# A change to a kernel

A Trainium2 kernel in Tile. Each change is traced through the code before it is run; then its result is given, and at the end why.

## The inputs

From the reference program:

~~~python
D_MODEL = 1024
BATCH = 1
SEQ = 256
DEPTH = 4
GRID_W = 64
CTX_LEN = 256
N_MIXERS = 4
BLOCK = 128
EPS = 1e-6
ROPE_BASE = 10000.0
ADALN_CHUNKS = 6
ATT_HEADS = 16
ATT_KV_HEADS = 4
ATT_GROUP = ATT_HEADS // ATT_KV_HEADS
ATT_HEAD_DIM = D_MODEL // ATT_HEADS
ATT_IN_DIM = (ATT_HEADS + 2 * ATT_KV_HEADS) * ATT_HEAD_DIM
WINDOW = 128
SSM_D_INNER = 2 * D_MODEL
SSM_HEAD_DIM = 64
SSM_HEADS = SSM_D_INNER // SSM_HEAD_DIM
SSM_GROUPS = 4
SSM_HPG = SSM_HEADS // SSM_GROUPS
SSM_STATE = 128
SSM_CONV = 5
SSM_CONV_DIM = SSM_D_INNER + 2 * SSM_GROUPS * SSM_STATE
SSM_IN_DIM = SSM_D_INNER + SSM_CONV_DIM + 2 * SSM_HEADS
ML_HEADS = 8
ML_QK_DIM = D_MODEL // (2 * ML_HEADS)
ML_V_DIM = D_MODEL // ML_HEADS
ML_IN_DIM = 2 * ML_HEADS * ML_QK_DIM + 2 * ML_HEADS * ML_V_DIM + 4 * ML_HEADS
MLA_HEADS = 16
MLA_Q_RANK = D_MODEL // 4
MLA_KV_RANK = D_MODEL // 4
MLA_NOPE = 64
MLA_ROPE = 32
MLA_V = 64
MLA_IN_DIM = MLA_Q_RANK + MLA_KV_RANK + MLA_ROPE
MOE_GROUPS = 4
~~~

The reference program's inputs, by name, type and shape:

~~~text
x: float32 [1, 256, 1024]
c: float32 [1, 1024]
ctx: float32 [1, 256, 1024]
c_ctx: float32 [1024]
norm1_g: float32 [4, 1024]
norm2_g: float32 [4, 1024]
w_mod: float32 [4, 1024, 6144]
b_mod: float32 [4, 6144]
moe_w_group: float32 [4, 1024, 4]
moe_b_group: float32 [4, 4]
moe_w_expert: float32 [4, 1024, 16]
moe_b_expert: float32 [4, 16]
moe_w_gate: float32 [4, 16, 1024, 256]
moe_w_up: float32 [4, 16, 1024, 256]
moe_w_down: float32 [4, 16, 256, 1024]
attn_w_in: float32 [1, 1024, 1536]
attn_sink: float32 [1, 16]
attn_w_out: float32 [1, 1024, 1024]
ssm_w_in: float32 [1, 1024, 5184]
ssm_conv_w: float32 [1, 5, 3072]
ssm_conv_b: float32 [1, 3072]
ssm_dt_bias: float32 [1, 2, 32]
ssm_a_log: float32 [1, 2, 32]
ssm_d: float32 [1, 2, 32]
ssm_norm_g: float32 [1, 2048]
ssm_w_out: float32 [1, 2048, 1024]
mlstm_w_in: float32 [1, 1024, 3104]
mlstm_gate_b: float32 [1, 4, 8]
mlstm_norm_g: float32 [1, 1024]
mlstm_w_out: float32 [1, 1024, 1024]
mla_w_in: float32 [1, 1024, 544]
mla_q_norm_g: float32 [1, 256]
mla_w_q_up: float32 [1, 256, 1536]
mla_kv_norm_g: float32 [1, 256]
mla_w_kv_up: float32 [1, 256, 2048]
mla_w_out: float32 [1, 1024, 1024]
final_norm_g: float32 [1024]
~~~

## The kernel

This version passes the check below. Parts that the changes do not touch are left out, as marked.

~~~python
from collections import deque
from contextlib import ExitStack
import concourse.bass as bass
import concourse.tile as tile
from concourse import mybir
F32 = mybir.dt.float32
F32R = mybir.dt.float32r
BF = mybir.dt.bfloat16
I32 = mybir.dt.int32
AF = mybir.ActivationFunctionType
OP = mybir.AluOpType
AX = mybir.AxisListType
PSUM = bass.MemoryType.PSUM
DRAM = bass.MemoryType.DRAM
D = 1024
EPS = 1e-6
NEG = -1.0e30
TINY = 1.0e-37
class Trunk:
    def __init__(self, ctx, tc, I, K, out, slots=128, opts=None):
        self.ctx, self.tc, self.nc, self.I, self.K, self.out = ctx, tc, tc.nc, I, K, out
        self.o = dict(ring=4, wl=9, manual=False, stop=None)
        self.o.update(opts or {})
        self.C = slots
        self.fq = deque()
    def setup(self):
        ctx, tc, nc, o = self.ctx, self.tc, self.nc, self.o
        self.const = ctx.enter_context(tc.tile_pool(name="const", bufs=1))
        self.S = ctx.enter_context(tc.tile_pool(name="small", bufs=4))
        self.H = ctx.enter_context(tc.tile_pool(name="stream", bufs=1))
        self.P = ctx.enter_context(tc.tile_pool(name="psum", bufs=1, space=PSUM))
        self.DR = ctx.enter_context(tc.tile_pool(name="dram", bufs=1, space=DRAM))
        if o["manual"]:
            ctx.enter_context(tc.manual_schedule())
        I, K = self.I, self.K
        self.X = [self.const.tile([128, D], F32, name=f"x{t}") for t in range(4)]
        cc = self.const.tile([128, 2, 8], F32, name="cc")
# ... lines 38 to 40 left out
        ij = self.const.tile([128, 128], F32, name="vrows", bufs=2)
        nc.gpsimd.iota(ij, pattern=[[1, 128]], base=0, channel_multiplier=-1,
                       allow_small_or_imprecise_dtypes=True)
        def mask(op, dt, name):
            m = self.const.tile([128, 128], dt, name=name)
            nc.vector.tensor_scalar(m, ij, 0.0, None, op0=op)
            return m
# ... lines 48 to 52 left out
        self.onesb = self.const.tile([128, 128], BF, name="onesb")
        nc.vector.memset(self.onesb, 1.0)
        self.onesf = self.const.tile([128, 128], F32, name="onesf")
        nc.vector.memset(self.onesf, 1.0)
        self.mhalf = self.const.tile([128, 1], F32, name="mhalf")
        nc.gpsimd.memset(self.mhalf, -0.5)
        self.mjle = self.const.tile([128, 128], BF, name="mjle")
        nc.vector.tensor_scalar(self.mjle, ij, 0.0, NEG, op0=OP.is_gt, op1=OP.mult)
        self.mjge = self.const.tile([128, 128], BF, name="mjge")
        nc.vector.tensor_scalar(self.mjge, ij, 0.0, NEG, op0=OP.is_lt, op1=OP.mult)
        th = self.const.tile([128, 2, 8], F32, name="cth")
        nc.scalar.activation(th, cc, AF.Tanh, scale=0.5)
        nc.vector.tensor_scalar(th, th, 0.5, 0.5, op0=OP.mult, op1=OP.add)
        self.cs = self.const.tile([128, 8, 32], F32, name="cs")
# ... lines 67 to 69 left out
        self.slot = self.const.tile([128, 128], BF, name="slot")
        nc.gpsimd.iota(self.slot, pattern=[[1, 128]], base=0, channel_multiplier=0,
                       allow_small_or_imprecise_dtypes=True)
        self.thr = self.const.tile([128, 4, 4], F32, name="thr")
# ... lines 74 to 76 left out
        self.tokv = self.const.tile([128, 4, 2, 3], BF, name="tokv")
# ... lines 78 to 81 left out
        self.odd = self.const.tile([128, 8, 2], F32, name="odd")
        nc.gpsimd.iota(self.odd, pattern=[[0, 8], [64, 2]], base=0, channel_multiplier=0,
                       allow_small_or_imprecise_dtypes=True)
        self.rb = self.const.tile([128, 4, 20], F32, name="rb")
        nc.gpsimd.dma_start(self.rb[:, :, 0:4], I["moe_b_group"].unsqueeze(0).to_broadcast([128, 4, 4]))
        nc.gpsimd.dma_start(self.rb[:, :, 4:20], I["moe_b_expert"].unsqueeze(0).to_broadcast([128, 4, 16]))
        self.flag = self.const.tile([128, 1], F32, name="flag")
        nc.vector.memset(self.flag, float(self.o.get("force", 0)))
        gr = self.const.tile([128, 128], F32, name="vrows", bufs=2)[:32]
        nc.scalar.dma_start(gr, I["norm1_g"].rearrange("i (j p) -> (i j) p", p=128))
        ps = self.P.tile([128, 512], F32, name="tr", bufs=2)
        nc.tensor.transpose(ps[:, :32], gr, self.ident[:32, :32])
        self.n1 = self.const.tile([128, 4, 8], F32, name="n1")
        nc.vector.tensor_copy(self.n1, ps[:, :32].rearrange("p (i j) -> p i j", j=8))
    def vectors(self):
# ... lines 97 to 99 left out
        T = lambda nm, shape: self.const.tile(shape, F32, name=nm)
        self.cw, self.ng, self.dsk = T("cw", [128, 144]), T("ng", [128, 16]), T("dskip", [128, 16])
        r0, r1 = (self.const.tile([128, 128], F32, name="vrows", bufs=2)[:n] for n in (120, 44))
# ... lines 103 to 135 left out
    def load_x(self):
        for t in range(4):
            src = self.I["ctx"] if t < 2 else self.I["x"]
            self.nc.scalar.dma_start(self.X[t], src[0, (t % 2) * 128:(t % 2 + 1) * 128, :])
    def wload(self, src, shape):
        t = self.H.tile([128, 2048], F32, name="w", bufs=self.o["ring"])
        n = 1
        for s in shape[1:]:
            n *= s
        v = t[:, :n]
        if len(shape) == 3:
            v = v.rearrange("p (a b) -> p a b", b=shape[2])
        self.nc.sync.dma_start(v, src)
        return v
    def pool(self, name, side="left"):
        return self.tc.tile_pool(name=name, bufs=1, reuse_waits="tile", side=side)
    def acc(self):
        return self.P.tile([128, 512], F32, name="acc", bufs=3)
    def tr(self):
        return self.P.tile([128, 512], F32, name="tr", bufs=2)
    def core(self):
        return self.P.tile([128, 512], F32, name="core", bufs=2)
    def split(self, pool, w, shape, name="split", bufs=3):
        hi = pool.tile(shape, F32R, name=name + "_hi", bufs=bufs)
        lo = pool.tile(shape, F32R, name=name + "_lo", bufs=bufs)
        self.nc.scalar.activation(hi, w, AF.Copy)
        self.nc.vector.tensor_sub(lo, w, hi)
        return hi, lo
    def mm3(self, ps, a, b, start, stop):
        mm = self.nc.tensor.matmul
        mm(ps, a[0], b[0], start=start, stop=False)
        mm(ps, a[0], b[1], start=False, stop=False)
        mm(ps, a[1], b[0], start=False, stop=stop)
    def mod_round(self, i, r):
        nc, I = self.nc, self.I
        st = {}
        def step(j):
            if j == 0:
                st["ps"] = self.P.tile([128, 512], F32, name="wm", bufs=1)
                st["b"] = (self.const if r == 2 else self.lay).tile([128, 512], F32, name=f"mod{r}", bufs=1)
# ... lines 176 to 186 left out
        def fin():
            m = st["b"]
            nc.vector.tensor_add(m, st["ps"], m)
            if r == 0:
# ... lines 191 to 193 left out
                A = self.S.tile([128, 2, 8], F32, name="A1", bufs=2)
                B = self.S.tile([128, 2, 8], F32, name="B1", bufs=2)
# ... lines 196 to 204 left out
            if r == 2:
                n2 = self.lay.tile([128, 512], F32, name="mod0")[:64]
# ... lines 207 to 210 left out
            lat = (self.const if r == 2 else self.lay).tile([128, 512], F32, name=f"lat{r}", bufs=1)
# ... lines 212 to 216 left out
    def mod_rows(self, pool, name, r, k):
        rows = []
        for s in range(2):
            d = pool.tile([128, D], F32, name=f"{name}{s}")
            for h in range(2):
                g = 32 * (2 * k + h)
                self.nc.gpsimd.partition_broadcast(d[:, h * 512:(h + 1) * 512], self.mod[r][s][g:g + 1, :])
            rows.append(d)
        return rows
    def fill(self, n=1):
        for _ in range(n):
            if self.fq:
                self.fq.popleft()()
    def drain(self):
        while self.fq:
            self.fq.popleft()()
    def rstd(self, x, junk, n=D):
        nc = self.nc
        ss = self.S.tile([128, 1], F32, name="ss")
        nc.scalar.activation(junk, x, AF.Square, accum_out=ss)
        v = self.S.tile([128, 1], F32, name="var")
        nc.vector.tensor_scalar(v, ss, 1.0 / n, EPS, op0=OP.mult, op1=OP.add)
        r = self.S.tile([128, 1], F32, name="rstd")
        self.last_pow = nc.gpsimd.tensor_tensor(r, v, self.mhalf, op=OP.pow)
        return r
    def norm1(self, pool, hpool=None):
        nc = self.nc
        hpool = hpool or pool
        self.hhi = [hpool.tile([128, 2, 512], F32R, name=f"hhi{q}") for q in range(4)]
        self.hlo = [hpool.tile([128, 2, 512], F32R, name=f"hlo{q}") for q in range(4)]
        for t in range(4):
            s = t // 2
            xn = pool.tile([128, D], F32, name="xn", bufs=2)
            r = self.rstd(self.X[t], xn)
            nc.vector.tensor_scalar(xn, self.X[t], r, None, op0=OP.mult)
            for h in range(2):
# ... lines 253 to 256 left out
                hf = pool.tile([128, 4, 128], F32, name="hf", bufs=2)
# ... lines 258 to 273 left out
    def h(self, j, c0=0, c1=512):
        return self.hhi[j // 2][:, j % 2, c0:c1], self.hlo[j // 2][:, j % 2, c0:c1]
    def wcols(self, w, c0, n, k0=0, kn=8):
        return [self.wload(w[(k0 + q) * 128:(k0 + q + 4) * 128, c0:c0 + n].rearrange("(j p) n -> p j n", p=128),
                           [128, 4, n]) for q in range(0, kn, 4)]
    def blk(self, pool, tiles, c, n=256, **kw):
        r = []
        for v in tiles:
            hi, lo = self.split(pool, v[:, :, c:c + n], [128, 4, n], **kw)
            r += [(hi[:, j, :], lo[:, j, :]) for j in range(4)]
        return r
    def blocks(self, pool, w, c0, n, k0=0, kn=8, **kw):
        for a in range(0, n, 512):
            m = min(512, n - a)
            tiles = self.wcols(w, c0 + a, m, k0, kn)
            for b in range(0, m, 256):
                yield (a + b) // 256, self.blk(pool, tiles, b, **kw)
    def rows_proj(self, ps, W, t):
        for j in range(8):
            self.mm3(ps, self.h(j, t * 128, (t + 1) * 128), W[j], j == 0, j == 7)
    def residual(self, pool, ps, t, c0, scale=None, last=False, bufs=2):
        nc = self.nc
        tmp = pool.tile([128, 512], F32, name="restmp", bufs=bufs)
        g = self.g1[t // 2][:, c0:c0 + 512]
        if scale is None:
            nc.vector.tensor_mul(tmp, ps, g)
        else:
            nc.vector.scalar_tensor_tensor(tmp, ps, scale, g, op0=OP.mult, op1=OP.mult)
        x = self.X[t][:, c0:c0 + 512]
        (nc.vector if last else nc.gpsimd).tensor_add(x, x, tmp)
    def out_proj(self, pool, w, lhs, tiles, k0=0, nk=8, scale=None, name="wo", bufs=5, kc=2, rb=2):
        nc = self.nc
        for nb in range(2):
            W = []
            for v in self.wcols(w, nb * 512, 512, k0, nk):
                for q in range(0, 4, kc):
                    hi, lo = (pool.tile([128, kc, 512], F32R, name=name + n, bufs=bufs) for n in "hl")
# ... lines 311 to 318 left out
    def route(self, pool, keep, i, tiles, C, dense=False):
        nc, I, T = self.nc, self.I, len(tiles)
        n = T * 128
        wr = pool.tile([128, 8, 96], F32, name="wr")
# ... lines 323 to 325 left out
        hd = None if dense else self.DR.tile([n, D], F32, name=f"hd{i}")
        hT = []
        pr = self.core()
        for ti, t in enumerate(tiles):
            s = t // 2
            h2 = pool.tile([128, D], F32, name="h2", bufs=4)
# ... lines 332 to 336 left out
            hT.append(pool.tile([128, 8, 128], F32, name="h2T", bufs=4 if dense else 2))
# ... lines 338 to 348 left out
        S = lambda nm, shape, dt=F32: pool.tile([128, *shape], dt, name=nm)
# ... lines 350 to 352 left out
        def ranks(v, m, nm):
            d = S(nm + "d", [m, 4, 4])
            nc.vector.tensor_tensor(d, v.unsqueeze(2).to_broadcast([128, m, 4, 4]),
                                    v.unsqueeze(3).to_broadcast([128, m, 4, 4]), op=OP.subtract)
            nc.vector.tensor_tensor(d, d, self.thr.unsqueeze(1).to_broadcast([128, m, 4, 4]), op=OP.is_ge)
            r = S(nm + "r", [m, 4])
            nc.vector.tensor_reduce(r, d, axis=AX.X, op=OP.add)
            return r
        G = lg[:, :, 0:4]
# ... lines 362 to 374 left out
        def weights():
# ... lines 376 to 381 left out
            v = S("pickv", [T, 2, 16])
            nc.vector.tensor_mul(v, a12, lg[:, :, 4:20].unsqueeze(2).to_broadcast([128, T, 2, 16]))
            m = S("pickm", [T, 2])
            nc.vector.tensor_reduce(m, v, axis=AX.X, op=OP.add)
            w = keep.tile([128, 2, T], F32, name="pickw")
            self.w1, self.w2 = w[:, 0, :], w[:, 1, :]
            nc.vector.tensor_sub(self.w2, m[:, :, 1], m[:, :, 0])
            nc.scalar.activation(self.w2, self.w2, AF.Exp)
            nc.vector.scalar_tensor_tensor(den, self.w2, 1.0, den, op0=OP.add, op1=OP.mult)
            nc.vector.reciprocal(self.w1, den)
            nc.vector.tensor_mul(self.w2, self.w2, self.w1)
        if dense:
# ... lines 394 to 396 left out
            for k, w in enumerate((self.w1, self.w2)):
                nc.vector.tensor_mul(a12[:, :, k, :], a12[:, :, k, :], w.unsqueeze(2).to_broadcast([128, T, 16]))
            nc.vector.tensor_add(self.comb, a12[:, :, 0, :], a12[:, :, 1, :])
            return
# ... lines 401 to 408 left out
        U = 16 // par
        ev = S("ev", [T * 2, U, 3], BF)
        au = a12.rearrange("p t k e -> p (t k) e")
        if par == 2:
            av = S("av", [T * 2, U])
            nc.vector.tensor_reduce(av, au.rearrange("p t (u q) -> p t u q", q=2), axis=AX.X, op=OP.add)
            au = av
        nc.vector.tensor_mul(ev, au.unsqueeze(3).to_broadcast([128, T * 2, U, 3]),
                             self.tokv[:, :T].rearrange("p t k c -> p (t k) c").unsqueeze(2).to_broadcast([128, T * 2, U, 3]))
        place = pp[:, :16 * T].rearrange("p (t e) -> p t e", e=16)
        if par == 2:
            far = S("far", [T, 16])
            nc.vector.tensor_scalar(far, place, float(C), 200.0, op0=OP.is_ge, op1=OP.mult)
            nc.vector.tensor_add(far, far, self.odd.rearrange("p a b -> p (a b)").unsqueeze(1).to_broadcast([128, T, 16]))
            nc.vector.tensor_add(far, far, place)
            place = far
        pk = S("pk", [T, 2, 16])
        nc.vector.tensor_mul(pk, a12, place.unsqueeze(2).to_broadcast([128, T, 2, 16]))
        ps = S("ps", [T * 2])
        nc.vector.tensor_reduce(ps, pk.rearrange("p t k e -> p (t k) e"), axis=AX.X, op=OP.add)
        oh = S("oh", [T * 2, 128], BF)
        for q in range(0, T * 2, 4):
            nc.vector.tensor_tensor(oh[:, q:q + 4], self.slot.unsqueeze(1).to_broadcast([128, 4, 128]),
                                    ps[:, q:q + 4].unsqueeze(2).to_broadcast([128, 4, 128]), op=OP.is_equal)
        pl = self.core()
        for q in range(T * 2):
# ... lines 435 to 440 left out
        self.gi, self.si = (keep.tile([128, U], I32, name=k) for k in ("gi", "si"))
# ... lines 442 to 450 left out
    def experts_dense(self, pool, i, tiles):
        nc, I = self.nc, self.I
        acc = [pool.tile([128, D], F32, name=f"dacc{ti}") for ti in range(len(tiles))]
# ... lines 454 to 477 left out
    def gated(self, pool, pg):
        nc = self.nc
        a = pool.tile([128, 256], F32, name="act", bufs=2)
        nc.scalar.activation(a, pg[:, :256], AF.Tanh, scale=0.5)
        nc.vector.scalar_tensor_tensor(a, a, 1.0, pg[:, :256], op0=OP.add, op1=OP.mult)
        nc.vector.scalar_tensor_tensor(a, a, 0.5, pg[:, 256:], op0=OP.mult, op1=OP.mult)
        return a
    def act_T(self, pool, a, split=False):
# ... lines 486 to 490 left out
        if split:
            ah, al = (pool.tile([128, 2, 128], F32R, name="actT" + k, bufs=2) for k in "hl")
# ... lines 493 to 495 left out
        aT = pool.tile([128, 2, 128], F32, name="actT", bufs=2)
        nc.scalar.activation(aT, v, AF.Copy)
        return aT
    def eload(self, src):
        pool, name, bufs = self.rings[self.ne % len(self.rings)]
        self.ne += 1
        t = pool.tile([128, 2048], F32, name=name, bufs=bufs)
        self.nc.sync.dma_start(t, src)
        return t
    def expert_weights(self, i, e):
        I = self.I
        return (self.eload(I["moe_w_gate"][i, e].rearrange("(p j) f -> p (j f)", j=8)),
                self.eload(I["moe_w_up"][i, e].rearrange("(p j) f -> p (j f)", j=8)),
                self.eload(I["moe_w_down"][i, e].rearrange("(p j) d -> p (j d)", j=2)))
    def experts(self, pool, i, tiles, C, yd):
# ... lines 511 to 513 left out
        xgs = [pool.tile([128, D], F32, name=f"xg{k}") for k in range(2)]
# ... lines 515 to 517 left out
        def lo_part(lo, v, hi):
            cnt[0] += 1
            (nc.gpsimd if cnt[0] % 4 == 0 else nc.vector).tensor_sub(lo, v, hi)
        def chunk(parts):
            hi = pool.tile([128, 2, 512], F32R, name="ehi", bufs=4)
            lo = pool.tile([128, 2, 512], F32R, name="elo", bufs=4)
            for k, v in enumerate(parts):
                nc.scalar.activation(hi[:, k, :], v, AF.Copy)
                lo_part(lo[:, k, :], v, hi[:, k, :])
            return hi, lo
        def fetch(u):
# ... lines 529 to 532 left out
            if par == 1:
                x = [pool.tile([128, 8, 128], F32R, name="xT" + k, bufs=2) for k in "hl"]
            else:
                x = pool.tile([128, 8, 128], F32, name="xT", bufs=2)
# ... lines 537 to 567 left out
        def down(u, wd, a):
# ... lines 569 to 582 left out
            y = pool.tile([128, D], F32, name="y", bufs=2)
# ... lines 584 to 588 left out
        U = 16 // par
# ... lines 590 to 597 left out
    def combine(self, yd, tiles):
        nc = self.nc
        for ti, t in enumerate(tiles):
            y = self.wload(yd[ti * 256:(ti + 1) * 256, :].rearrange("(p k) d -> p k d", k=2), [128, 2, D])
            ya, yb = y[:, 0, :], y[:, 1, :]
            nc.scalar.activation(ya, ya, AF.Copy, scale=self.w1[:, ti:ti + 1])
            nc.vector.scalar_tensor_tensor(ya, yb, self.w2[:, ti:ti + 1], ya, op0=OP.mult, op1=OP.add)
            nc.vector.tensor_mul(ya, ya, self.g2[t // 2])
            x = self.X[t]
            nc.gpsimd.tensor_add(x[:, :384], x[:, :384], ya[:, :384])
            nc.vector.tensor_add(x[:, 384:], x[:, 384:], ya[:, 384:])
    def attn(self):
        nc, I, K = self.nc, self.I, self.K
        w_in = I["attn_w_in"][0]
        with ExitStack() as right, ExitStack() as left:
            pa = right.enter_context(self.pool("a_core", "right"))
            kz = [pa.tile([128, 2, 512], F32, name=f"kz{a}") for a in range(2)]
            vr = pa.tile([128, 4, 256], F32, name="vr")
            qT = [[pa.tile([128, 2, 512], F32, name=f"qT{a}{g}") for g in range(2)] for a in range(2)]
# ... lines 617 to 631 left out
    def attn_proj(self, pool, w_in, kz, vr, qT):
        nc, I, K = self.nc, self.I, self.K
        cosd = pool.tile([128, 2, 64], F32, name="cosd")
        sind = pool.tile([128, 2, 64], F32, name="sind")
        nc.gpsimd.dma_start(cosd, K["rope64_cos"].rearrange("(t p) d -> p t d", p=128))
        nc.gpsimd.dma_start(sind, K["rope64_sin"].rearrange("(t p) d -> p t d", p=128))
        def rope(dst, src, t, nh):
            if t < 2:
                nc.scalar.activation(dst, src, AF.Copy)
                return
            c = cosd[:, t - 2, :].unsqueeze(1).to_broadcast([128, nh, 64])
            m = pool.tile([128, nh, 64], F32, name="ropetmp", bufs=2)
            nc.vector.tensor_mul(m, src, c)
            for h in range(2):
                sn = sind[:, t - 2, h * 32:(h + 1) * 32].unsqueeze(1).to_broadcast([128, nh, 32])
                nc.vector.tensor_mul(dst[:, :, h * 32:(h + 1) * 32], src[:, :, (1 - h) * 32:(2 - h) * 32], sn)
            nc.vector.tensor_add(dst, dst, m)
        self.norm1(pool)
        heads = lambda v: v.rearrange("p (h d) -> p h d", d=64)
        for nb, W in self.blocks(pool, w_in, D, 512):
            for t in range(4):
# ... lines 653 to 658 left out
                kr = pool.tile([128, 256], F32, name="kr", bufs=2)
# ... lines 660 to 668 left out
        for kv, W in self.blocks(pool, w_in, 0, D):
            if kv % 2 == 0:
                qrs = [pool.tile([128, 4, 2, 64], F32, name=f"qr{t}") for t in range(4)]
# ... lines 672 to 690 left out
    def attn_core(self, pool, pout, kz, vr, qT):
        nc, I = self.nc, self.I
        sink = pool.tile([128, 16], F32, name="sink")
        nc.gpsimd.dma_start(sink, I["attn_sink"][0:1, :].to_broadcast([128, 16]))
        nsink = pool.tile([128, 16], F32, name="nsink")
        nc.vector.tensor_scalar(nsink, sink, -1.0, None, op0=OP.mult)
        ohi = [pout.tile([128, 2, 512], F32R, name=f"ohi{v}") for v in range(4)]
        olo = [pout.tile([128, 2, 512], F32R, name=f"olo{v}") for v in range(4)]
        for t in range(4):
            nk = 2 if t < 2 else 4
            tok = slice(t * 128, (t + 1) * 128)
            for kv in range(4):
                PT = [pool.tile([128, 2, 4, 128], F32, name="PT", bufs=4) for _ in range(nk // 2)]
                nm = pool.tile([128, 4], F32, name="nm", bufs=3)
                sm = pool.tile([128, 4], F32, name="sm", bufs=3)
                es = pool.tile([128, 4], F32, name="es", bufs=3)
                pr = []
                for g in range(4):
# ... lines 709 to 716 left out
                    mx = self.S.tile([128, 1], F32, name="mx")
                    nc.vector.tensor_reduce(mx, ps[:, :nk * 128], axis=AX.X, op=OP.max)
                    nc.vector.tensor_scalar(nm[:, g:g + 1], mx, -0.125, nsink[:, hd:hd + 1], op0=OP.mult, op1=OP.min)
                    p = pool.tile([128, 512], F32, name="p", bufs=8)
                    nc.scalar.activation(p[:, :nk * 128], ps[:, :nk * 128], AF.Exp, bias=nm[:, g:g + 1], scale=0.125,
                                         accum_out=sm[:, g:g + 1])
                    pr.append(p)
                nc.vector.tensor_add(es, nm, sink[:, 4 * kv:4 * kv + 4])
                nc.scalar.activation(es, es, AF.Exp)
                nc.vector.tensor_add(sm, sm, es)
                nc.vector.reciprocal(sm, sm)
# ... lines 728 to 750 left out
    def ssm(self):
        with self.pool("s_h") as ph:
            with self.pool("s_pre") as pool:
                self.norm1(pool, ph)
                self.ssm_gates(pool, ph)
            with self.pool("s_late") as pl, self.pool("s_mid") as pm, self.pool("s_main") as pool:
                self.ssm_main(pool, pl, pm)
    def split8(self, pool, tiles, cols, m, name, bufs):
        hi = pool.tile([128, 8, m], F32R, name=name + "_hi", bufs=bufs)
        lo = pool.tile([128, 8, m], F32R, name=name + "_lo", bufs=bufs)
        for q, v in enumerate(tiles):
            k = slice(4 * q, 4 * q + 4)
            self.nc.scalar.activation(hi[:, k, :], v[:, :, cols], AF.Copy)
            self.nc.vector.tensor_sub(lo[:, k, :], v[:, :, cols], hi[:, k, :])
        return hi, lo
    def cols_proj(self, ps, W):
        for j in range(8):
            self.mm3(ps, (W[0][:, j, :], W[1][:, j, :]), self.h(j), j == 0, j == 7)
    def log1p_exp_neg_abs(self, pool, x, name):
        nc = self.nc
        n, m = x.shape
        e = pool.tile([n, m], F32, name=name + "e")
        u = pool.tile([n, m], F32, name=name + "u")
        nc.scalar.activation(e, x, AF.Abs)
        nc.scalar.activation(e, e, AF.Exp, scale=-1.0)
        nc.vector.tensor_scalar(u, e, 1.0, None, op0=OP.add)
        nc.vector.scalar_tensor_tensor(e, u, -1.0, e, op0=OP.add, op1=OP.subtract)
        nc.scalar.activation(u, u, AF.Ln)
        nc.vector.tensor_sub(u, u, e)
        return u
    def ssm_gates(self, pool, keep):
# ... lines 782 to 784 left out
        W = self.split8(pool, tiles, slice(0, 64), 64, "wdt", 1)
# ... lines 786 to 788 left out
        x = pool.tile([64, 512], F32, name="dtx")
# ... lines 790 to 793 left out
        T = lambda nm, p=keep: p.tile([128, 4, 64], F32, name=nm)
        self.dt, self.ac, self.ddt, self.etot = T("dt_row"), T("ac_row"), T("ddt"), T("etot")
        a_row = T("a_row", pool)
        for src, dst in ((x, self.dt), (lg, a_row)):
# ... lines 798 to 805 left out
        for d in range(2):
            nc.vector.tensor_copy(self.ac[:, :, 32 * d:32 * d + 32],
                                  p2[:, d * 128:(d + 1) * 128].rearrange("p (c h) -> p c h", c=4))
        tot = p2[:, 256:512].rearrange("p (c h) -> p c h", c=4)
        nc.vector.tensor_sub(self.ddt, tot, self.ac)
        nc.scalar.activation(self.ddt, self.ddt, AF.Exp)
        nc.vector.tensor_mul(self.ddt, self.ddt, self.dt)
        nc.scalar.activation(self.etot, tot, AF.Exp)
        p2 = self.tr()
        for c in range(4):
            nc.tensor.transpose(p2[:64, c * 128:(c + 1) * 128], self.ac[:, c, :], self.ident)
        acT = pool.tile([64, 512], F32, name="acT")
        nc.vector.tensor_copy(acT, p2[:64, :])
        self.acd = self.DR.tile([64, 512], F32, name="acd")
        nc.gpsimd.dma_start(self.acd, acT)
    def conv_silu(self, pool, ps, f, out):
        nc = self.nc
        y = pool.tile([128, 512], F32, name="cy", bufs=2)
# ... lines 824 to 833 left out
    def wpair(self, c0, c1):
        w_in = self.I["ssm_w_in"][0]
        t = self.H.tile([128, 2048], F32, name="w", bufs=self.o["ring"]).rearrange("p (j n) -> p j n", n=128)
        for k, c in enumerate((c0, c1)):
            self.nc.sync.dma_start(t[:, 8 * k:8 * k + 8, :], w_in[:, c:c + 128].rearrange("(j p) n -> p j n", p=128))
        return t
    def cols128(self, pool, ps, t, k):
        for q in range(2):
            hi, lo = (pool.tile([128, 4, 128], F32R, name="wc" + n, bufs=4) for n in "hl")
            v = t[:, 8 * k + 4 * q:8 * k + 4 * q + 4, :]
            self.nc.scalar.activation(hi, v, AF.Copy)
            self.nc.gpsimd.tensor_sub(lo, v, hi)
            for j in range(4):
                self.mm3(ps, (hi[:, j, :], lo[:, j, :]), self.h(4 * q + j), q == 0 and j == 0, q == 1 and j == 3)
    def ssm_main(self, pool, late, mid):
        nc = self.nc
        T = lambda nm, bufs=1, p=pool: p.tile([128, 512], F32, name=nm, bufs=bufs)
        tok = lambda c: slice(c * 128, (c + 1) * 128)
        seg = lambda v: v.rearrange("p (c l) -> p c l", c=4)
        def bc(g):
            BT, CT, Br = T("xs", 3), T("CT", 2), T("Br", 2)
            CB = [T("CBf", 2), T("CBb", 2)]
# ... lines 856 to 867 left out
            for d, m in ((0, self.ge), (1, self.le)):
                nc.vector.tensor_mul(seg(CB[d]), seg(p2), m.unsqueeze(1).to_broadcast([128, 4, 128]))
            return CT, Br, CB
        def px(ft):
            w = self.wpair(2048 + 128 * ft, 128 * ft)
            ps = self.acc()
            self.cols128(mid, ps, w, 0)
            xs = T("xs", 3)
            self.conv_silu(pool, ps, ft, xs)
            p2 = self.tr()
            for c in range(4):
                nc.tensor.transpose(p2[:, tok(c)], xs[:, tok(c)], self.ident)
            xr = T("xr", 2)
            nc.scalar.activation(xr, p2, AF.Copy)
            return w, xs, xr
        def head(ft, w, xs, xr, CT, Br, CB, gs, first):
            xv = xr.rearrange("p (c h e) -> p c h e", c=4, h=2)
            u, ud = [], []
            for d in range(2):
                hs = slice(32 * d + 2 * ft, 32 * d + 2 * ft + 2)
                for lst, src, nm in ((ud, self.ddt, "ud"), (u, self.dt, "u")):
                    v = T(nm, 2, late)
                    nc.vector.tensor_mul(v.rearrange("p (c h e) -> p c h e", c=4, h=2), xv,
                                         src[:, :, hs].unsqueeze(3).to_broadcast([128, 4, 2, 64]))
                    lst.append(v)
            M, CE = [], []
            for d in range(2):
                e = 32 * d + 2 * ft
                A = pool.tile([128, 2, 4, 128], F32, name="A", bufs=2)
                nc.gpsimd.dma_start(A.rearrange("p h c l -> p (h c l)"),
                                    self.acd[e:e + 2, :].rearrange("(o h) n -> o (h n)", o=1).to_broadcast([128, 1024]))
                m = pool.tile([128, 2, 4, 128], F32, name="M", bufs=2)
                for h in range(2):
                    for c in range(4):
                        nc.vector.tensor_scalar(m[:, h, c, :], A[:, h, c, :], self.ac[:, c, e + h:e + h + 1], 0.0,
                                                op0=OP.subtract, op1=OP.min)
                mf = m.rearrange("p h c l -> p (h c l)")
                nc.scalar.activation(mf, mf, AF.Exp)
                mh = m.rearrange("p h c l -> p h (c l)")
                nc.vector.tensor_mul(mh, mh, CB[d].unsqueeze(1).to_broadcast([128, 2, 512]))
                Af = A.rearrange("p h c l -> p (h c l)")
                nc.scalar.activation(Af, Af, AF.Exp)
                Ah = A.rearrange("p h c l -> p h (c l)")
                nc.gpsimd.tensor_mul(Ah, Ah, CT.unsqueeze(1).to_broadcast([128, 2, 512]))
                M.append(m)
                CE.append(A)
            st = {}
            for d, order in ((0, (0, 1, 2, 3)), (1, (1, 0, 3, 2))):
# ... lines 916 to 919 left out
                sv = late.tile([128, 3, 128], F32, name=f"st{d}")
# ... lines 921 to 932 left out
            zt = T("zt", 1, late)
            nc.scalar.activation(zt, ps, AF.Tanh, scale=0.5)
            nc.vector.scalar_tensor_tensor(zt, zt, 1.0, ps, op0=OP.add, op1=OP.mult)
            py = self.core()
# ... lines 937 to 951 left out
            hi, lo = (late.tile([128, 512], F32R, name=f"y{k}{ft % 4}") for k in "hl")
            ng = self.ng[:, ft:ft + 1]
            nc.scalar.activation(hi, y, AF.Copy, scale=ng)
            nc.vector.scalar_tensor_tensor(lo, y, ng, hi, op0=OP.mult, op1=OP.subtract)
            return hi, lo
        def out(g, gs, ys):
            pn = self.core()
            for t in range(4):
                nc.tensor.matmul(pn[:, t:t + 1], gs[:, tok(t)], self.onesf[:, 0:1], start=True, stop=True)
            rs = mid.tile([128, 4], F32, name="grstd", bufs=2)
            nc.vector.tensor_scalar(rs, pn[:, 0:4], 1.0 / 512, EPS, op0=OP.mult, op1=OP.add)
            nc.gpsimd.tensor_tensor(rs, rs, self.mhalf.to_broadcast([128, 4]), op=OP.pow)
            self.out_proj(mid, self.I["ssm_w_out"][0], lambda k, t: (ys[k][0][:, tok(t)], ys[k][1][:, tok(t)]), range(4),
                          k0=4 * g, nk=4, scale=lambda t: rs[:, t:t + 1], name="wc", bufs=4, kc=1, rb=1)
        grp = bc(0)
        cur = px(0)
# ... lines 968 to 977 left out
    def mlstm(self):
        with ExitStack() as left, ExitStack() as right:
            pq = left.enter_context(self.pool("m_qkv"))
            qT = [pq.tile([128, 512], F32, name=f"qT{a}") for a in range(4)]
            kT = [pq.tile([128, 512], F32, name=f"kT{a}") for a in range(4)]
            va = [pq.tile([128, 8, 130], F32, name=f"va{t}") for t in range(4)]
            gt = {}
            with self.pool("m_h") as ph:
# ... lines 986 to 989 left out
                og = [po.tile([128, D], F32, name=f"og{t}") for t in range(4)]
# ... lines 991 to 997 left out
    def mlstm_gates(self, pool, keep, gt):
# ... lines 999 to 1003 left out
        for k in range(2):
            wz = pool.tile([128, 8, 64], F32, name="wgz", bufs=2)
# ... lines 1006 to 1013 left out
            x = pool.tile([64, 512], F32, name=f"gx{k}")
# ... lines 1015 to 1017 left out
        lg = self.log1p_exp_neg_abs(pool, fg, "lf")
        nc.vector.scalar_tensor_tensor(fg, fg, 0.0, lg, op0=OP.min, op1=OP.subtract)
        zero = pool.tile([64, 128], F32, name="zero")
        nc.gpsimd.memset(zero, 0.0)
        bc = pool.tile([64, 512], F32, name="bcum")
        cm = pool.tile([64, 512], F32, name="cmax")
# ... lines 1024 to 1026 left out
        def fl(v, d):
            return v[:, ::-1] if d else v
# ... lines 1029 to 1035 left out
        mp = pool.tile([64, 4], F32, name="mprev")
        cl = pool.tile([64, 4], F32, name="clast")
# ... lines 1038 to 1050 left out
        self.cmd = self.DR.tile([2, 4, 8, 128], F32, name="cmd")
# ... lines 1052 to 1054 left out
        ws = pool.tile([64, 512], F32, name="ws")
        wi = pool.tile([64, 512], F32, name="wint")
        for v, col in ((ws, cl), (wi, mp)):
            v3, c3 = v.rearrange("p (c n) -> p c n", c=4), col.unsqueeze(2).to_broadcast([64, 4, 128])
            if v is ws:
                nc.vector.tensor_sub(v3, r.rearrange("p (c n) -> p c n", c=4), c3)
            else:
                nc.vector.tensor_sub(v3, c3, cm.rearrange("p (c n) -> p c n", c=4))
            nc.scalar.activation(v, v, AF.Exp)
        em = bc
        nc.vector.tensor_add(em, bc, cm)
        nc.scalar.activation(em, em, AF.Exp, scale=-1.0)
        cw = pool.tile([64, 4], F32, name="cw")
        nc.vector.tensor_sub(cw, mp, cl)
        nc.scalar.activation(cw, cw, AF.Exp)
        cwd = self.DR.tile([64, 4], F32, name="cwd")
        nc.gpsimd.dma_start(cwd, cw)
        gt["cw"] = keep.tile([128, 2, 4, 4], F32, name="cwb")
# ... lines 1073 to 1076 left out
        for nm, v in (("r", r), ("ws", ws), ("wi", wi), ("em", em)):
# ... lines 1078 to 1080 left out
            gt[nm] = keep.tile([128, 4, 2, 8], F32, name="g_" + nm)
            nc.vector.tensor_copy(gt[nm], p2[:, :256].rearrange("p (c d h) -> p c d h", c=4, d=2)[:, :, :, :8])
    def mlstm_proj(self, pool, qT, kT, va, og):
        nc, I = self.nc, self.I
        w_in = I["mlstm_w_in"][0]
        for c0, dst, sc in ((0, qT, 1.0), (512, kT, 0.125)):
            tiles = self.wcols(w_in, c0, 512)
            for a in range(4):
                W = self.split8(pool, tiles, slice(128 * a, 128 * a + 128), 128, "split", 3)
                ps = self.acc()
                self.cols_proj(ps, W)
                nc.scalar.activation(dst[a], ps, AF.Copy, scale=sc)
            self.fill(4)
        for t in range(4):
# ... lines 1095 to 1102 left out
        ngr = pool.tile([128, D], F32, name="ngr")
        nc.gpsimd.dma_start(ngr, I["mlstm_norm_g"].to_broadcast([128, D]))
        for nb, W in self.blocks(pool, w_in, 2048, 1024):
            k = slice(256 * nb, 256 * nb + 256)
            for t in range(4):
                ps = self.acc()
                self.rows_proj(ps[:, :256], W, t)
                nc.scalar.activation(og[t][:, k], ps[:, :256], AF.Tanh, scale=0.5)
                nc.vector.scalar_tensor_tensor(og[t][:, k], og[t][:, k], 1.0, ngr[:, k], op0=OP.add, op1=OP.mult)
            self.fill(2)
        self.drain()
    def mlstm_core(self, pool, qT, kT, va, og, gt):
# ... lines 1115 to 1118 left out
        for c in range(4):
# ... lines 1120 to 1122 left out
            for d in range(2):
                if (c, d) in ((3, 0), (2, 1)):
                    continue
                v = pool.tile([128, 512], F32, name="kw", bufs=6)
                nc.vector.tensor_mul(v.rearrange("p (h e) -> p h e", h=8), p2.rearrange("p (h e) -> p h e", h=8),
                                     gt["ws"][:, c, d, :].unsqueeze(2).to_broadcast([128, 8, 64]))
                kw[c, d] = v
        for d, order in ((0, (0, 1, 2, 3)), (1, (1, 0, 3, 2))):
            for n in range(3):
                c, nx = order[n], order[n + 1]
                s = pool.tile([128, 4, 130], F32, name=f"cst{d}{n}")
# ... lines 1134 to 1148 left out
        for c in range(4):
            qz = pool.tile([128, 8, 128], F32, name="qz", bufs=2)
# ... lines 1151 to 1155 left out
            SD = []
            for d in range(2):
                m = pool.tile([128, 8, 128], F32, name="SD", bufs=3)
                nc.gpsimd.dma_start(m.rearrange("p h n -> p (h n)"),
                                    self.cmd[d, c].rearrange("(o h) n -> o (h n)", o=1).to_broadcast([128, D]))
                nc.vector.tensor_sub(m, gt["r"][:, c, d, :].unsqueeze(2).to_broadcast([128, 8, 128]), m)
                nc.vector.tensor_scalar(m, m, 0.0, None, op0=OP.min)
                nc.scalar.activation(m, m, AF.Exp)
                nc.vector.tensor_mul(m, m, (self.ge, self.le)[d].unsqueeze(1).to_broadcast([128, 8, 128]))
                SD.append(m)
            for q in range(2):
# ... lines 1167 to 1174 left out
            hs = pool.tile([128, D], F32, name="hs", bufs=2)
            for hd in range(8):
# ... lines 1177 to 1185 left out
                for d in range(2):
                    o = slice(d * 130, d * 130 + 130)
                    num = pool.tile([128, 130], F32, name="num", bufs=4)
                    if (c, d) in st:
                        nc.scalar.activation(num, pi[:, o], AF.Copy, scale=gt["wi"][:, c, d, hd:hd + 1])
                        nc.vector.tensor_add(num, num, pn[:, o])
                    else:
                        nc.scalar.activation(num, pn[:, o], AF.Copy)
                    den = self.S.tile([128, 1], F32, name="mden")
# ... lines 1195 to 1202 left out
            sq = pool.tile([128, D], F32, name="hsq")
            ss = pool.tile([128, 8], F32, name="hss", bufs=2)
# ... lines 1205 to 1209 left out
            nc.vector.scalar_tensor_tensor(og[c].rearrange("p (h e) -> p h e", h=8),
                                           og[c].rearrange("p (h e) -> p h e", h=8), 0.5,
                                           ss.unsqueeze(2).to_broadcast([128, 8, 128]), op0=OP.mult, op1=OP.mult)
    def rows_T(self, pool, x, t, hi, lo, n=8):
        nc = self.nc
        for q in range(0, n, 4):
            ps = self.tr()
            for j in range(4):
                nc.tensor.transpose(ps[:, j * 128:(j + 1) * 128], x[:, (q + j) * 128:(q + j + 1) * 128], self.ident)
            for u in range(2):
                v = ps[:, u * 256:(u + 1) * 256].rearrange("p (j k) -> p j k", j=2)
                a, b = (m[q // 2 + u][:, :, t * 128:(t + 1) * 128] for m in (hi, lo))
                nc.scalar.activation(a, v, AF.Copy)
                nc.vector.tensor_sub(b, v, a)
    def mlstm_out(self, pool, og):
        yh, yl = ([pool.tile([128, 2, 512], F32R, name=f"m{k}{q}") for q in range(4)] for k in "hl")
        for t in range(4):
            self.rows_T(pool, og[t], t, yh, yl)
        sl = lambda m, k, t: m[k // 2][:, k % 2, t * 128:(t + 1) * 128]
        self.out_proj(pool, self.I["mlstm_w_out"][0], lambda k, t: (sl(yh, k, t), sl(yl, k, t)), range(4))
    def mla(self):
        with ExitStack() as right, ExitStack() as left:
            with self.pool("l_lat") as pz:
                cq = [pz.tile([128, 2, 256], F32R, name="cq" + k) for k in "hl"]
                ckv = [pz.tile([128, 2, 512], F32R, name="ckv" + k) for k in "hl"]
                krT = pz.tile([128, 512], F32, name="krT")
# ... lines 1236 to 1239 left out
                kT = [pa.tile([128, 2, 512], F32, name=f"kT{a}") for a in range(8)]
                vr = [pa.tile([128, D], F32, name=f"vr{t}") for t in range(4)]
                qT = [pa.tile([128, 4, 256], F32, name=f"qT{q}") for q in range(4)]
# ... lines 1243 to 1245 left out
            o = [[po.tile([128, 2, 256], F32R, name=f"o{k}{q}") for q in range(4)] for k in "hl"]
# ... lines 1247 to 1253 left out
    def rope32(self, pool, x, t, rp, n):
        nc = self.nc
        co, si = (v[:, t - 2, :].unsqueeze(1).to_broadcast([128, n, 32]) for v in rp)
        a = pool.tile([128, 16, 32], F32, name="ropea")[:, :n]
        b = pool.tile([128, 16, 32], F32, name="ropeb")[:, :n]
        nc.vector.tensor_mul(a, x, co)
        for h in range(2):
            k, o = slice(16 * h, 16 * h + 16), slice(16 - 16 * h, 32 - 16 * h)
            nc.vector.tensor_mul(b[:, :, k], x[:, :, o], si[:, :, k])
        nc.vector.tensor_add(x, a, b)
    def mla_down(self, pool, cq, ckv, krT, rp):
# ... lines 1265 to 1268 left out
        kr = [pool.tile([128, 96], F32, name=f"krow{t}") for t in range(4)]
        def lat(ps, t0, t, g0, dst):
            x = pool.tile([128, 256], F32, name="lrow", bufs=2)
# ... lines 1272 to 1276 left out
            f = pool.tile([128, 2, 128], F32, name="lrowT", bufs=2)
            for j in range(2):
                nc.scalar.activation(f[:, j, :], p2[:, j * 128:(j + 1) * 128], AF.Copy, scale=gn[:, g0 + j:g0 + j + 1])
            a, b = (m[:, :, t0 * 128:(t0 + 1) * 128] for m in dst)
            nc.scalar.activation(a, f, AF.Copy)
            nc.vector.tensor_sub(b, f, a)
        W = []
        for j0, n in ((0, 6), (6, 2)):
            v = self.wload(w_in[j0 * 128:(j0 + n) * 128, 256:544].rearrange("(j p) n -> p j n", p=128), [128, n, 288])
            for q in range(0, n, 3):
                m = min(3, n - q)
                hi, lo = self.split(pool, v[:, q:q + m, :], [128, m, 288], name="lkv")
                W += [(hi[:, j, :], lo[:, j, :]) for j in range(m)]
        for t in range(4):
# ... lines 1291 to 1295 left out
            if t >= 2:
                self.rope32(pool, kr[t][:, 64:96].unsqueeze(1), t, rp, 1)
        p2 = self.tr()
        for t in range(4):
# ... lines 1300 to 1308 left out
    def mla_up(self, pool, cq, ckv, krT, rp, kT, vr, qT):
# ... lines 1310 to 1312 left out
        qr = [pool.tile([128, 16, 96], F32, name=f"qrow{t}") for t in range(2)]
# ... lines 1314 to 1331 left out
        for nb in range(4):
# ... lines 1333 to 1335 left out
            for a in range(2):
# ... lines 1337 to 1343 left out
                nc.vector.tensor_copy(d[0:64, 1, :], ps[64:128, :])
                nc.vector.tensor_copy(d[64:96, :, :], krT[64:96, :].unsqueeze(1).to_broadcast([32, 2, 512]))
            for t in range(4):
                ps = self.acc()
# ... lines 1348 to 1352 left out
    def mla_core(self, pool, kT, vr, qT, ohi, olo):
        nc, I = self.nc, self.I
        sc = 96.0 ** -0.5
        for a in range(8):
            po = self.core()
            PT = []
            for h in range(2):
                hd = 2 * a + h
                pt = pool.tile([128, 4, 2, 128], F32, name="PT", bufs=4)
                for t in range(2):
# ... lines 1363 to 1365 left out
                    mx = self.S.tile([128, 1], F32, name="mx")
                    nc.vector.tensor_reduce(mx, ps, axis=AX.X, op=OP.max)
                    nc.vector.tensor_scalar(mx, mx, -sc, None, op0=OP.mult)
                    sm = self.S.tile([128, 1], F32, name="lsum")
                    p = pool.tile([128, 512], F32, name="p", bufs=6)
                    nc.scalar.activation(p, ps, AF.Exp, bias=mx, scale=sc, accum_out=sm)
                    nc.vector.reciprocal(sm, sm)
                    nc.vector.tensor_scalar(p, p, sm, None, op0=OP.mult)
# ... lines 1374 to 1391 left out
    def final(self):
        nc = self.nc
        with self.pool("final") as pool:
            g = pool.tile([128, D], F32, name="fg")
            nc.gpsimd.dma_start(g, self.I["final_norm_g"].rearrange("(o n) -> o n", o=1).to_broadcast([128, D]))
            for t in (2, 3):
                y = pool.tile([128, D], F32, name="fy", bufs=2)
                r = self.rstd(self.X[t], y)
                nc.vector.scalar_tensor_tensor(y, self.X[t], r, g, op0=OP.mult, op1=OP.mult)
                nc.sync.dma_start(self.out[0, (t - 2) * 128:(t - 1) * 128, :], y)
    def run(self):
        self.setup()
        if self.o.get("first"):
            self.vectors()
        if self.layers():
            return
        fi = self.const.tile([128, 1], I32, name="flagi")
        self.nc.vector.tensor_copy(fi, self.flag)
        over = self.nc.values_load(fi[0:1, 0:1])
        with self.tc.If(over > 0):
            self.load_x()
            self.layers(dense=True)
    def layers(self, dense=False):
        first, stop = self.o.get("first", 0), self.o["stop"]
        mixers = [self.attn, self.ssm, self.mlstm, self.mla]
        for i in range(first, 4):
            self.layer, self.mod = i, {}
            with self.pool("layer") as self.lay:
# ... lines 1420 to 1430 left out
                R = keep.enter_context(self.pool("moe", "right"))
# ... lines 1432 to 1440 left out
            else:
                yd = self.DR.tile([256 * len(tiles), D], F32, name=f"yd{i}")
# ... lines 1443 to 1456 left out
    def dump(self):
        for t in range(4):
            self.nc.sync.dma_start(self.out[t * 128:(t + 1) * 128, :], self.X[t])
        return True
def constants():
    import numpy as np
    c = {}
    for n, rot in (("rope64", 64), ("rope32", 32)):
        row = np.repeat(np.arange(4), 64).astype(np.float32)
        col = np.tile(np.arange(64), 4).astype(np.float32)
# ... lines 1467 to 1473 left out
_INS = ['x', 'c', 'ctx', 'c_ctx', 'norm1_g', 'norm2_g', 'w_mod', 'b_mod', 'moe_w_group', 'moe_b_group',
# ... lines 1475 to 1478 left out
def kernel(**inputs):
# ... lines 1480 to 1484 left out
    for name in _INS:
        a = _np.ascontiguousarray(inputs[name])
        arrays[f"in_{name}_dram"] = a
        I[name] = nc.dram_tensor(f"in_{name}_dram", a.shape, mybir.dt.from_np(a.dtype), kind="ExternalInput").ap()
    for name, a in constants().items():
        arrays[f"const_{name}_dram"] = a
        K[name] = nc.dram_tensor(f"const_{name}_dram", a.shape, F32, kind="ExternalInput").ap()
    out = nc.dram_tensor("out_0_dram", (1, 256, D), F32, kind="ExternalOutput").ap()
# ... lines 1493 to 1498 left out
~~~

## The check

Each version is built for the chip and then run in the instruction-level simulator with its race detector on. The run must end, and the outputs must be finite and agree with the reference within bounds. A version can fail by a data race, a semaphore race, a deadlock, NaN or inf, wrong values, a read of memory that it has not written, or a refusal by the build. The simulator fills memory that was never written with NaN and refuses most reads of bytes that still belong to an earlier tile. Tile gives a tile its slot at its first write; tiles of one tag take their slots in the order in which the code first writes them, while other ready work may be reordered; a deadlock over slots is found when the kernel is built.

## Change 1, to the kernel above

~~~diff
--- before.py
+++ after.py
@@ -897,14 +897,13 @@
                 nc.gpsimd.dma_start(A.rearrange("p h c l -> p (h c l)"),
                                     self.acd[e:e + 2, :].rearrange("(o h) n -> o (h n)", o=1).to_broadcast([128, 1024]))
                 m = pool.tile([128, 2, 4, 128], F32, name="M", bufs=2)
-                for h in range(2):
-                    for c in range(4):
-                        nc.vector.tensor_scalar(m[:, h, c, :], A[:, h, c, :], self.ac[:, c, e + h:e + h + 1], 0.0,
-                                                op0=OP.subtract, op1=OP.min)
+                acs = self.ac[:, :, e:e + 2].rearrange("p c h -> p h c").unsqueeze(3).to_broadcast([128, 2, 4, 128])
+                nc.vector.tensor_sub(m, A, acs)
                 mf = m.rearrange("p h c l -> p (h c l)")
                 nc.scalar.activation(mf, mf, AF.Exp)
                 mh = m.rearrange("p h c l -> p h (c l)")
-                nc.vector.tensor_mul(mh, mh, CB[d].unsqueeze(1).to_broadcast([128, 2, 512]))
+                nc.vector.scalar_tensor_tensor(mh, mh, 1.0, CB[d].unsqueeze(1).to_broadcast([128, 2, 512]),
+                                               op0=OP.min, op1=OP.mult)
                 Af = A.rearrange("p h c l -> p (h c l)")
                 nc.scalar.activation(Af, Af, AF.Exp)
                 Ah = A.rearrange("p h c l -> p h (c l)")
~~~

### Trace

1. Hunk one, in `head` inside `ssm_main`: eight `tensor_scalar` calls per direction, each (A minus a per-partition `self.ac` scalar) followed by `min` with 0.0, are replaced by a view `acs` of `self.ac` and one `tensor_sub(m, A, acs)`. Hunk two: `tensor_mul(mh, mh, CB[d]...)` becomes `scalar_tensor_tensor` with `op0=OP.min` against 1.0 and `op1=OP.mult`. Tags `A` and `M`, shapes, pools and DMAs are unchanged. No PSUM bank is named.

2. Does `acs` index the same scalars? `self.ac` is `[128, 4, 64]`. For ft=0, d=0, e=0: `self.ac[:, :, 0:2]` is [128, 4, 2]; the rearrangement gives [128, 2, 4] with steps h=1, c=64; `unsqueeze(3)` and the broadcast give [128, 2, 4, 128] with a last step of 0. Element (h, c, l) is `ac[p, c, h]`, as `self.ac[:, c, e + h:e + h + 1]` was. For ft=7, d=1: e=46, columns 46 and 47. For ft=15, d=1: e=62, columns 62 and 63, inside 64. The indexing closes.

3. Are the operands legal? `tensor_sub` has three free dims, (2, 4, 128), with fp32 SBUF inputs and output, all at partition 0. That keeps to the 3-D patterns the Trainium skill gives for the two-tensor layout. The zero step is on an input, not on the output. The `scalar_tensor_tensor` takes [128, 2, 512] in place, with a leading zero-step input and an immediate of 1.0. Both inputs start in quadrant 0, so the different-quadrant hang condition is not met. No space is added.

4. Who writes the bytes before these reads? `A` is filled by the `nc.gpsimd.dma_start` from `self.acd`, all 1024 columns. `self.ac` is filled for both d in `ssm_gates`, by the `tensor_copy` to `self.ac[:, :, 32 * d:32 * d + 32]`. `m` is written whole, 2*4*128, before `activation(mf, mf, AF.Exp)`. The later `activation(Af, Af, AF.Exp)` overwrites A after the subtraction; Tile tracks that write-after-read, now against one instruction instead of eight. The `M` ring has two slots and each direction makes one tile, so the first-write order is the same. Races and slots close here.

5. Is the algebra equal? exp(min(x, 0)) equals min(exp(x), 1) in real arithmetic. On kept entries x is at most about 0, so both forms agree up to table error. On masked entries `CB` holds an exact zero from `tensor_mul(seg(CB[d]), seg(p2), m...)`, and a finite factor times zero is zero. Ordinary values do not become wrong.

6. What reaches the Exp on masked entries? For d=0 the mask is `self.ge`, named for column not below partition. `ac` serves as the cumulative log decay: `ddt` is exp(tot - ac) times `dt`, and `etot` is exp(tot). With decreasing ac, an entry with l < s has x = ac_l - ac_s > 0. With s=127 and l=0 it is nearly the whole decay of a 128-token chunk. Formerly `op1=OP.min` with 0.0 capped x before the Exp; now no line does.

7. How large can x be? fp32 exp overflows above about 88.7. A mean decay of 0.7 per token, the size of softplus(0) with a unit rate, gives 127*0.7 = 88.9; a rate of several units goes far beyond. The decay inputs and the lines forming `a_row` are partly left out, so the size is not settled by the printed code. With 64 head-direction columns, one fast head is enough.

8. Does an overflow survive to the output? exp gives +inf in `m`; the new min against 1.0 makes it 1, and times zero it becomes 0. inf*0 is therefore avoided and no NaN follows. The inf does stand in `m` between the ScalarE write and the VectorE read. Whether the simulator objects to a non-finite intermediate is not shown; the check lists NaN or inf as a failure.

9. Remaining places: `Af` exponentiates ac itself, non-positive, so it stays finite. `Ah` and the matmuls are untouched.

10. Weighing: indexing, legality, ordering and final algebra close. The riskiest access is the Exp on uncapped `mf`; the line closing its value is `op0=OP.min` with 1.0, but only after the write. If decays are as large as the removed cap suggests, inf turns up on the way; otherwise the version passes. The forecast leans narrowly to a non-finite intermediate, possible rather than certain.

Verdict before the run: it produces NaN or inf (chance of passing: 45 in 100).

### Result

The version produced NaN or inf.

~~~text
NonfiniteError: dt.float32@M_5512_set:[[1024, 128], [1, 1024]]_acted has 25725 nonfinite elements, 19.626617431640625%
~~~

## Trying a fix

Steps 6 to 8 found this fault. `M_5512_set` is a tile of tag `M`, `_acted` fits the Exp on `mf`, and 25725 of its 128 * 1024 elements are the 19.63 percent. The cap must come before that Exp.

~~~diff
--- before.py
+++ after.py
@@ -901,4 +901,5 @@
                 nc.vector.tensor_sub(m, A, acs)
                 mf = m.rearrange("p h c l -> p (h c l)")
+                nc.vector.tensor_scalar(mf, mf, 0.0, None, op0=OP.min)
                 nc.scalar.activation(mf, mf, AF.Exp)
                 mh = m.rearrange("p h c l -> p h (c l)")
~~~

Every input of the Exp is now at most 0, so its result is finite and about 1 at most; the later `min` with 1.0 changes next to nothing, and masked entries still become zero through `CB`. The added instruction works in place on the same `M` slot with one SBUF input, adds no tile, and is ordered by Tile between the subtraction and the Exp. The small remaining risk is a second fault in the broadcast view that the first one hid. Chance of passing: 95 in 100.

The patched version passed the check.

The run confirms that limiting the difference before the Exp clears the non-finite elements and that the `acs` view passes; the patched version was not run on a chip. The patch cures the fault. It gives up part of the fusion: one more VectorE pass, with `op0=OP.min` against 1.0 left almost redundant. "The cap must come before that Exp" is too narrow, since another bound on its argument would do.

## Why change 1 failed

The deciding rule comes from the check and the message: a non-finite result of an activation fails, even if a later line would bound it. Before the change, `op1=OP.min` against 0.0 bounded each difference before `activation(mf, mf, AF.Exp)` read it.

By the code, a chip would likely be unharmed: `op0=OP.min` with 1.0 turns +inf into 1 before the zero multiplies it. This was not run.

The trace in hindsight. The forecast was right. Steps 6 to 8 decided it, and they hold.

The failing run settles the doubts left in steps 7 and 8: the decays are large enough to overflow, and the simulator does object to a non-finite intermediate. The pass of the patched version bears out steps 2 to 4 on the view, the operands and the order. Steps 6, 7 and 9 rested on left-out lines for the sign and size of `ac`; step 7 said so for the size. Step 8's path from inf to 1 was not seen through to the output, since the check stopped earlier and the patched version makes no such inf.

To carry over. When a clamp before an Exp is moved to after it, check the largest argument on masked entries too: the later `min` and the zero mask may save the product, but where that argument overflows the Exp, the Exp's own output is already non-finite, and this check refuses it.
